# A change to a kernel

A Trainium2 kernel in raw Bass. Each change is traced through the code before it is run; then its result is given, and at the end why.

## The inputs

From the reference program:

~~~python
D_MODEL = 1024
BATCH = 1
SEQ = 4096
DEPTH = 1
CHUNK = 64
HEAD_DIM = 64
A_Q_HEADS = 8
A_KV_HEADS = 2
A_GROUP = A_Q_HEADS // A_KV_HEADS
A_WINDOW = 128
A_BACK_CHUNKS = A_WINDOW // CHUNK - 1
A_WIDTH = A_Q_HEADS * HEAD_DIM
A_KV_WIDTH = A_KV_HEADS * HEAD_DIM
B_HEADS = 8
B_BACK_CHUNKS = 8
B_MAX_REL = 128
B_WIDTH = B_HEADS * HEAD_DIM
N_BRANCHES = 2
ROT_DIM = HEAD_DIM // 4
ROPE_THETA = 500000.0
EPS = 1e-5
NEG_INF = -1e30
IN_SPLITS = [A_WIDTH, A_KV_WIDTH, A_KV_WIDTH, A_WIDTH,
             B_WIDTH, B_WIDTH, B_WIDTH, B_WIDTH,
             D_MODEL, D_MODEL]
IN_TOTAL = int(sum(IN_SPLITS))
kernel_name = "hybrid_swa_sink_chunked_relpos_block"
_drawn_inputs = setup_inputs
def setup_inputs(seed: int = 0) -> dict:
    key = jax.random.key(seed)
    ks = jax.random.split(key, 12)
    f32 = jnp.float32
    x = jax.random.normal(ks[0], (BATCH, SEQ, D_MODEL), f32)
    norm_g = 1.0 + 0.02 * jax.random.normal(ks[1], (DEPTH, D_MODEL), f32)
    w_in = jax.random.normal(ks[2], (DEPTH, D_MODEL, IN_TOTAL), f32) * D_MODEL ** -0.5
    a_sinks = 0.5 * jax.random.normal(ks[3], (DEPTH, A_Q_HEADS), f32)
    b_rel_bias = 0.1 * jax.random.normal(ks[4], (DEPTH, B_HEADS, 2 * B_MAX_REL + 1), f32)
    w_br_a = jax.random.normal(ks[5], (DEPTH, A_WIDTH, D_MODEL), f32) * A_WIDTH ** -0.5
    w_br_b = jax.random.normal(ks[6], (DEPTH, B_WIDTH, D_MODEL), f32) * B_WIDTH ** -0.5
    gate_bias = 0.02 * jax.random.normal(ks[7], (DEPTH, N_BRANCHES, D_MODEL), f32)
    w_out = jax.random.normal(ks[8], (DEPTH, D_MODEL, D_MODEL), f32) * D_MODEL ** -0.5
    final_g = 1.0 + 0.02 * jax.random.normal(ks[9], (D_MODEL,), f32)
    return {"x": x, "norm_g": norm_g, "w_in": w_in, "a_sinks": a_sinks,
            "b_rel_bias": b_rel_bias, "w_br_a": w_br_a, "w_br_b": w_br_b,
            "gate_bias": gate_bias, "w_out": w_out, "final_g": final_g}
def setup_inputs(seed=0):
    import zlib
    import numpy as np
    out = dict(_drawn_inputs(seed))
    spreads = {}
    factors = {'norm_g': 8.0, 'a_sinks': 8.0, 'b_rel_bias': 8.0, 'gate_bias': 8.0, 'final_g': 2.85}
    for name, (base, spread) in spreads.items():
        noise = np.random.default_rng([zlib.crc32(name.encode()), seed]).standard_normal(out[name].shape)
        drawn = base * np.exp(spread * noise) if base else spread * noise
        out[name] = __import__('jax').numpy.asarray(drawn.astype(out[name].dtype))
    for name, factor in factors.items():
        out[name] = (out[name] * factor).astype(out[name].dtype)
    return out
~~~

## The kernel

This version passes the check below. Parts that the changes do not touch are left out, as marked.

~~~python
import concourse.bass as bass
from concourse import mybir
import numpy as np
FP32 = mybir.dt.float32
FP32R = mybir.dt.float32r
BF16 = mybir.dt.bfloat16
ALU = mybir.AluOpType
ACT = mybir.ActivationFunctionType
AX = mybir.AxisListType
P = 128
D = 1024
KT = D // P
SEQ = 4096
BLK = 512
TT = BLK // P
NBLK = SEQ // BLK
HD = 64
HALF_ROT = HD // 8
PAIRS = 4
SETS = 2 * PAIRS
CHUNK = 64
A_KEYS = 2 * P
B_KEYS = 5 * P
B_HALF = B_KEYS // 2
BACK = B_KEYS // P - 1
NEG = -1e30
EPS = 1e-5
SCALE = HD ** -0.5
ORDER = [0, 4, 1, 5, 2, 6, 3, 7]
POS = {s: n for n, s in enumerate(ORDER)}
A_TURNS = [[(0, 0), (1, 0)], [(0, 1), (1, 1)], [(0, 2), (1, 2)], [(0, 3), (1, 3), (0, -1), (1, -1)]]
B_TURNS = [[(0, -1)], [(1, -1)], [(0, 0)], [(1, 0)], [(0, -2)], [(1, -2)], [(0, 1)], [(1, 1)],
           [(0, -3), (1, -3)], [(0, 2), (1, 2)], [(0, -4), (1, -4), (0, 3), (1, 3)]]
A_BURSTS = [[0], [1], [2], [3, -1]]
B_BURSTS = [[-1], [0], [-2], [1], [-3], [2], [-4, 3]]
A_OUT = (0, 1, 1, 0)
B_OUT = (0, 1, 0, 1, 0, 0, 1, 0, 0, 1, 0)
RING = 4
def turns_of(s):
    return A_TURNS if s < PAIRS else B_TURNS
def bursts_of(s):
    return A_BURSTS if s < PAIRS else B_BURSTS
def queries_of(s, j):
    back = 1 if s < PAIRS else BACK
    t0, t1 = max(j, 0), min(TT - 1, j + back)
    return t0, t1 - t0 + 1
def segments(s, u, first):
    out, col = [], 0
    for hh, j in turns_of(s)[u]:
        if first and j < 0:
            continue
        t0, n = queries_of(s, j)
        out.append((hh, j, t0, n, col))
        col += n * P
    assert col <= BLK
    return out
def weight_tiles():
    names = "k0 q0 v0 k4 q4 z0 q1 z4 k5 q5 z1 q2 z5 k6 q6 z2 q3 z6 k7 q7 z3 z7"
    tiles = [("vt", kk) for kk in range(O_TILES)] + [(t[0], int(t[1])) for t in names.split()]
    for d in range(AHEAD):
        tiles += [("ga", d), ("gb", d)]
    for d in range(KT):
        tiles.append(("br", d))
        if d + AHEAD < KT:
            tiles += [("ga", d + AHEAD), ("gb", d + AHEAD)]
    return tiles + [("o", e) for e in range(KT)]
AHEAD = 3
HALVES = 2
O_TILES = KT // HALVES
V_BANK = 1
SQUARED_AT = (4, 5, 8, 10)
SPREAD_AT = 12
BROADCAST_AT = 17
NORMED_AT = 18
TILES = weight_tiles()
NW = len(TILES)
assert NW % 2 == 0 and len(set(TILES)) == NW
O_BANKED = 2
A_BEATS = "T0 F G T1 V0 F H D T2 V1 S0 F E0 T3 V2 F S1 V3 F E1 F F S2 F E2 F F S3 F E3 F"
B_BEATS = "F T0 F G T1 F H D T2 V0 F T3 F T4 V1 S0 F T5 E0 F T6 V2 S1 F T7 E1 F T8 V3 S2 F T9 E2 V4 S3 T10 F E3 V5 F V6"
BEATS_QUARTERS = 12
NORM_AFTER = 4
EARLY = 1
ROW_PARTS = 4
SPLIT_AT = (3, 1)
KEPT = range(PAIRS - 1, SETS)
QUARTERS = 4
def block_plan():
    plan = []
    def tile(name, n):
        i = TILES.index((name, n))
        return [[("mm", i, c)] for c in range(QUARTERS - 1)] + [[("mm", i, QUARTERS - 1), ("job", name, n)]]
    def tiles(first, last):
        return [g for t in TILES[TILES.index(first):TILES.index(last) + 1] for g in tile(*t)]
    q, v, k4 = tile("q", 0), tile("v", 0), tile("k", 4)
    lead = [[("mm", n, c)] for n in range(O_TILES) for c in range(QUARTERS)]
    lead[0] = [("claim_v",), *lead[0]]
    lead[-1] = [*lead[-1], ("v_out",)]
    lead += [*tile("k", 0), q[0], [*q[1], ("rope_in_k", 0)], q[2], [("rope_k", 0), *q[3]],
             v[0], [*v[1], ("rope_in", 0)], v[2], [("rope", 0), *v[3]], [("turn_v", 0), *k4[0]], *k4[1:], *tile("q", 4)]
    for t in range(TT):
        at_ = QUARTERS * O_TILES + 15 + t
        lead[at_] = [("scores", 0, t), *lead[at_], ("exps", 0, t)]
        lead[2 * t + 1] = [*lead[2 * t + 1], ("square", t)]
        lead[2 * t + 7] = [*lead[2 * t + 7], ("finish", t)]
        lead[2 * t + 11] = [*lead[2 * t + 11], ("store", t)]
    for steps in lead:
        plan += steps
    fill = tiles(("z", 0), ("gb", AHEAD - 1))
    first_fill = TILES.index(("z", 0))
    for i in range(first_fill, TILES.index(("gb", AHEAD - 1)) + 1):
        name, s = TILES[i]
        at_ = QUARTERS * (i - first_fill + 1)
        if name == "q" and s < PAIRS:
            fill[at_] = [*fill[at_], ("rope_in", s)]
            fill[at_ + 3] = [("rope", s), *fill[at_ + 3]]
    fill += [[("mm", TILES.index(("br", 0)), 0)], [("mm", TILES.index(("br", 0)), 1), ("job", "ya", 0)]]
    for n, s in enumerate(ORDER):
        nxt = ORDER[n + 1] if n + 1 < SETS else None
        quarters = 0
        for beat in (A_BEATS if s < PAIRS else B_BEATS).split():
            kind, no = beat[0], int(beat[1:] or 0)
            if kind == "F":
                quarters += 1
                steps = fill.pop(0) if fill else []
                plan += steps
                open_ = any(x[0] == "mm" and (x[2] in (1, 2) or TILES[x[1]][0] == "br") for x in steps)
                if quarters >= NORM_AFTER and open_ and ("norm", s) not in plan:
                    plan.append(("norm", s))
            elif kind == "T":
                plan.append(("turn_p", s, no))
            elif kind == "V":
                plan.append(("values", s, no))
            elif kind == "S" and nxt is not None:
                plan.append(("scores", nxt, no))
            elif kind == "E" and nxt is not None:
                plan.append(("exps", nxt, no))
                if no == TT - 1 and nxt in KEPT:
                    plan.append(("keep_k", nxt))
            elif kind == "D":
# ... lines 141 to 200 left out
PLAN = block_plan()
def check_plan():
    assert [step[1] for step in PLAN if step[:1] == ("mm",) and step[2] == 0] == list(range(NW))
USES_ACC = ("job", "turn_v", "norm")
check_plan()
def numbered(steps, kinds):
    return {step: n for n, step in enumerate(s for s in steps if s[0] in kinds)}
BRANCH = (("job", "ya"), ("job", "yb"))
JOB = numbered([s for s in PLAN if s[:2] not in BRANCH], USES_ACC)
NJOB = len(JOB)
def accumulators():
    where, used, tiles, open_ = {}, [0, 0], 0, False
    for step in PLAN:
# ... lines 214 to 225 left out
        elif step in JOB:
# ... lines 227 to 233 left out
WHERE, ON_BANK = accumulators()
ROPE_NO = numbered(PLAN, ("rope_k", "rope"))
NROPE = PAIRS + 1
KEEP_NO = numbered(PLAN, ("keep_k", "keep_v"))
NKEEP = len(KEEP_NO)
NUNIT = 2 * SETS * TT
NTILE = SETS * TT
def turn_table(first):
    no, on = {}, [0, 0]
    for step in PLAN:
        if step[0] == "turn_p" and segments(step[1], step[2], first):
            engine = (A_OUT if step[1] < PAIRS else B_OUT)[step[2]]
            on[engine] += 1
            no[step[1:]] = (len(no), engine, on[engine])
    assert len(no) % RING == 0
    return no, on
FIRST_TURN, FIRST_ON = turn_table(True)
TURN, TURN_ON = turn_table(False)
def turns_for(s, v, first):
    table = FIRST_TURN if first else TURN
    return [(s, u) for u in range(len(turns_of(s)))
            if (s, u) in table and any(j in bursts_of(s)[v] for _, j, *_ in segments(s, u, first))]
def check_ring():
    for first, table in ((True, FIRST_TURN), (False, TURN)):
        done, at_ = {}, {}
        for i, step in enumerate(PLAN):
            if step[0] == "values":
                for turn in turns_for(step[1], step[2], first):
                    done[turn] = i
            elif step[0] == "turn_p":
                at_[step[1:]] = i
        order = list(table)
        for k, turn in enumerate(order):
            assert k < RING or done[order[k - RING]] < at_[turn], (first, turn)
check_ring()
def program(nc, x, x_t, w, near, far, sinks, norm_g, final_g, gate_b, rope_tab, eye, out):
    off = [(nc.sbuf_base + 63) // 64 * 64]
    def at(name, shape, dt, offset):
        return nc.alloc_sbuf_tensor_at(name, shape, dt, offset=offset)
    def sb(name, shape, dt=FP32):
        size = int(np.prod(shape[1:])) * (2 if dt == BF16 else 4)
        here = off[0]
        off[0] += (size + 63) // 64 * 64
        return at(name, shape, dt, here)
    h_hi = sb("h_hi", [P, KT, BLK], FP32R)
    h_lo = sb("h_lo", [P, KT, BLK], FP32R)
# ... lines 280 to 288 left out
    z0 = sb("z0", [P, BLK])
    z1_at = off[0]
    z = [z0, sb("z1", [P, BLK])]
    junk = at("junk", [P, D], BF16, z1_at)
    y_at = off[0]
    y_hi = sb("y_hi", [P, SETS, BLK], FP32R)
    y_lo = sb("y_lo", [P, SETS, BLK], FP32R)
    rows = at("rows", [P, TT, D], FP32, y_at)
    xt = at("xt", [P, KT, BLK], FP32, y_at + 4 * KT * BLK)
    m_at = off[0]
    m_hi = sb("m_hi", [P, KT, BLK], FP32R)
    m_lo = sb("m_lo", [P, KT, BLK], FP32R)
    probs_b = [at(f"probs_b{i}", [P, TT, B_KEYS], FP32, m_at + 4 * TT * B_KEYS * i) for i in range(2)]
    pt_at = m_at + 8 * TT * B_KEYS
    probs_t = [at(f"probs_t{i}", [P, BLK], FP32, pt_at + 4 * BLK * i) for i in range(RING)]
    pa_at = pt_at + 4 * BLK * RING
    assert pa_at + 4 * TT * A_KEYS <= off[0]
    y_lo_at = y_at + 4 * SETS * BLK
    pre = at("pre", [P, BLK], FP32, y_lo_at + 4 * BLK * 3)
    bias = sb("bias", [P, 9, A_KEYS])
    x_in0_at = off[0]
    x_in = [sb("x_in0", [P, D]), at("x_in1", [P, D], FP32, q_at)]
    probs_a = [at("probs_a0", [P, TT, A_KEYS], FP32, pa_at), at("probs_a1", [P, TT, A_KEYS], FP32, x_in0_at)]
    g_in = sb("g_in", [P, KT])
    g_out = sb("g_out", [P, D])
    cs = sb("cs", [P, 2, BLK])
    th = sb("th", [P, 2 * AHEAD, BLK])
    gate = sb("gate", [P, BLK])
    part_at = off[0]
    part = sb("part", [P, BLK])
    turned = at("turned", [P, BLK], FP32, part_at)
    whole_at = off[0]
    whole = sb("whole", [P, BLK])
    spread = at("spread", [P, TT, P], FP32, whole_at)
    ident = sb("ident", [P, P])
    rot = sb("rot", [P, BLK])
    far_sb = sb("far_sb", [P, 8])
    sink_sb = sb("sink_sb", [P, 8])
    gb_raw = sb("gb_raw", [P, 2 * KT])
    gb_half = sb("gb_half", [P, 2 * KT])
    sums = sb("sums", [P, 2, 2 * TT])
    negm = sb("negm", [P, 2, 2 * TT])
    mx = sb("mx", [P, 2])
    esink = sb("esink", [P, 2 * TT])
    den = sb("den", [P, 2 * TT])
    rden = sb("rden", [P, 2 * TT])
    ssq = sb("ssq", [P, 2, TT])
    var = sb("var", [P, 2, TT])
    rstd = sb("rstd", [P, 2, TT])
    mhalf = sb("mhalf", [P, TT])
    assert off[0] <= nc.sbuf_usable_end, (off[0], nc.sbuf_usable_end)
    acc = [nc.alloc_psum_tensor(f"acc{i}", [P, BLK], FP32) for i in range(2)]
    sc = [nc.alloc_psum_tensor(f"sc{i}", [P, 2, BLK], FP32) for i in range(2)]
    ps_pt = nc.alloc_psum_tensor("ps_pt", [P, BLK], FP32)
    ps_o = nc.alloc_psum_tensor("ps_o", [P, BLK], FP32)
# ... lines 344 to 348 left out
    sem = nc.alloc_semaphore
# ... lines 350 to 361 left out
    yb_read = sem("yb_read")
    x_spread = sem("x_spread")
    rstd_turned = sem("rstd_turned")
    xt_in = [sem(f"xt_in{i}") for i in range(2)]
    h_done = sem("h_done")
    o_used = sem("o_used")
    v_used = sem("v_used")
    v_out = [sem("v_out_act"), sem("v_out_dve")]
    o_full = sem("o_full")
    rows_added = sem("rows_added")
    scores_full = sem("scores_full")
    scores_shaped = sem("scores_shaped")
    max_ready = sem("max_ready")
    neg_ready = sem("neg_ready")
    probs_ready = sem("probs_ready")
    pt_full = sem("pt_full")
    pt_out = [sem("pt_out_act"), sem("pt_out_dve")]
    pair_valued = sem("pair_valued")
    rope_swapped = sem("rope_swapped")
    rope_cos = sem("rope_cos")
    rope_sin = sem("rope_sin")
    rope_done = sem("rope_done")
    cs_in = sem("cs_in")
    z_tanh = sem("z_tanh")
    sink_exp = sem("sink_exp")
    den_ready = sem("den_ready")
    rden_ready = sem("rden_ready")
    rows_ready = sem("rows_ready")
    y_whole = sem("y_whole")
    y_hi_done = sem("y_hi_done")
    y_done = sem("y_done")
    m_whole = sem("m_whole")
    m_hi_done = sem("m_hi_done")
    m_done = sem("m_done")
    kept = sem("kept")
    x_came = [sem(f"x_came{i}") for i in range(2)]
    x_ssq = sem("x_ssq")
    x_var = sem("x_var")
    x_rstd = sem("x_rstd")
    x_normed = sem("x_normed")
# ... lines 402 to 408 left out
    pool_waited = sem("pool_waited")
    zeroed = sem("zeroed")
    c_dve = sem("c_dve")
    N_CONSTS = 5
    ADDED = HALVES * TT - O_BANKED
    def x_tile(b, t):
        return rows[:, t, :] if isinstance(b, int) and b == 0 else x_in[t % 2][:, :]
    def xt_part(i):
        return slice(i * (KT // 2), (i + 1) * (KT // 2))
    def half_tile(half):
        return slice(half * (KT // 2) * P, (half + 1) * (KT // 2) * P)
    def split_at(step):
        half = SPLIT_AT.index(step[2])
        return step[1] + 2 - half, half
    def wait_full(eng, b, step):
        eng.wait_ge(acc_full, b * NJOB + (JOB[step] + 1))
    def wait_freed(eng, b, step):
        bank_, k = WHERE[step]
        eng.wait_ge(acc_free[bank_], b * ON_BANK[bank_] + (k + 1))
    def bank(step):
        return acc[WHERE[step][0]]
    def free(step):
        return acc_free[WHERE[step][0]]
    def tile_no(b, s, t):
        return b * NTILE + (POS[s] * TT + t)
    def unit(b, s, t, hh):
        return b * NUNIT + (POS[s] * 2 * TT + 2 * t + hh)
    def score_tile(s, hh, t):
        if s < PAIRS:
            return sc[hh][:, t % 2, 0:A_KEYS]
        return sc[hh][:, :, 0:B_HALF]
    def weights_of(s, hh, t):
        return (probs_a if s < PAIRS else probs_b)[hh][:, t, :]
    def head_no(s, hh):
        return s + PAIRS * hh if s < PAIRS else 2 * (s - PAIRS) + hh
    def a_begin(first, t):
        return P if first and t == 0 else CHUNK
    def wait_tile_loaded(eng, b, n):
        eng.wait_ge(w_in[n % 2], 16 * (b * (NW // 2) + (n // 2 + 1)))
    def early_half(n):
        name, idx = TILES[n]
        return name != "br" and not (name == "o" and idx % O_TILES == O_TILES - 1)
    NEARLY = sum(early_half(n) for n in range(NW))
    def wait_tile_used(eng, b, n, half):
# ... lines 453 to 459 left out
        elif name == "vt":
            eng.wait_ge(v_used, b * O_TILES + (idx + 1))
        elif name == "o":
            part_, kk = divmod(idx, O_TILES)
            if kk == O_TILES - 1:
                eng.wait_ge(o_full, b * (HALVES * TT) + TT * (part_ + 1))
            else:
                eng.wait_ge(o_used, b * (KT - HALVES) + (part_ * (O_TILES - 1) + kk + 1))
        else:
            wait_full(eng, b, ("job", name, idx))
    def wait_rows(eng, b):
        eng.wait_ge(rows_added, (b + 1) * ADDED)
        for t in range(O_BANKED):
            wait_freed(eng, b, ("claim_o", t))
    def turned_by(b, turn):
        if isinstance(b, int) and b == 0:
            return FIRST_TURN[turn][0] + 1
        return b * len(TURN) + (TURN[turn][0] + 1 + len(FIRST_TURN) - len(TURN))
    def turn_wait(eng, b, turn):
        if isinstance(b, int) and b == 0:
            _, engine, n = FIRST_TURN[turn]
            eng.wait_ge(pt_out[engine], n)
        else:
            _, engine, n = TURN[turn]
            eng.wait_ge(pt_out[engine], b * TURN_ON[engine] + (n + FIRST_ON[engine] - TURN_ON[engine]))
    def ring(first, turn):
        return probs_t[(FIRST_TURN if first else TURN)[turn][0] % RING]
    def wait_kept(eng, b, kind, s):
        eng.wait_ge(kept, (b - 1) * NKEEP + (KEEP_NO[(kind, s)] + 1))
    def blocks(eng, body):
        body(0, True, False)
        with eng.Fori(1, NBLK - 1) as b:
            body(b, False, False)
        body(NBLK - 1, False, True)
    blk = nc.Block()
    with blk as block:
        @block.sync
        def _(sp):
            def load_w(b, n):
                if n >= NW:
                    b, n = b + 1, n - NW
                g = b * NW + n
                if not (isinstance(b, int) and g < 2):
                    sp.wait_ge(w_split, 2 * g - 2)
                sp.dma_start(w_raw[n % 2][:, :], w[n]).then_inc(w_in[n % 2], 16)
            def load_x(b, t):
                sp.dma_start(x_in[t % 2][:, :], x[bass.ds(b * BLK + t * P, P), :]).then_inc(x_came[t % 2], 16)
            def load_xt(b, i):
                sp.dma_start(xt[:, xt_part(i), :],
                             x_t[bass.ds(b, 1), :, xt_part(i), :].rearrange("a p k t -> (a p) k t")).then_inc(xt_in[i], 16)
            def load_rows(b, part_):
                c = slice(part_ * (D // ROW_PARTS), (part_ + 1) * (D // ROW_PARTS))
                sp.dma_start(rows[:, :, c],
                             x[bass.ds(b * BLK, BLK), c].rearrange("(t p) d -> p t d", p=P)).then_inc(rows_in[part_], 16)
            def swap(b, step):
                wait_freed(sp, b, step)
                for h0 in (0, HD):
                    for to, src in ((h0, h0 + HALF_ROT), (h0 + HALF_ROT, h0)):
                        sp.dma_start(rot[to:to + HALF_ROT, :], pre[src:src + HALF_ROT, :]).then_inc(rope_swapped, 16)
            def store(b, t):
                sp.wait_ge(o_done, b * TT + (t + 1))
                sp.dma_start(out[bass.ds(b * BLK + t * P, P), :], rows[:, t, :]).then_inc(out_sent, 16)
            for t in range(TT):
                sp.dma_start(rows[:, t, :], x[t * P:(t + 1) * P, :]).then_inc(first_x_in[t], 16)
            sp.dma_start(g_in[:, :], norm_g).then_inc(norm_in, 16)
            sp.dma_start(ident[:, :], eye).then_inc(ident_in, 16)
            load_w(0, 0)
            for i in range(2):
                sp.dma_start(xt[:, xt_part(i), :], x_t[0][:, xt_part(i), :]).then_inc(xt_in[i], 16)
            load_w(0, 1)
            for dst, src in ((g_out[:, :], final_g), (bias[:, 0:8, :], near), (far_sb[:, :], far),
                             (sink_sb[:, :], sinks), (gb_raw[:, :], gate_b)):
                sp.dma_start(dst, src).then_inc(consts_in, 16)
            sp.dma_start(cs[:, :, :], rope_tab[0]).then_inc(cs_in, 16)
            sp.wait_ge(zeroed, 6)
            def body(b, first, last):
                for step in PLAN:
# ... lines 537 to 540 left out
                    elif step == ("scores", ORDER[-1], 0) and not last:
                        sp.wait_ge(rope_done, (b + 1) * NROPE)
                        sp.dma_start(cs[:, :, :], rope_tab[bass.ds(b + 1, 1)].rearrange("a p c t -> (a p) c t")).then_inc(cs_in, 16)
                    elif step[0] == "fetch_x" and not last:
                        t = step[1]
                        if t == 0:
                            sp.wait_ge(y_full, b * (2 * KT) + 2 * KT)
                        elif t >= 2:
                            sp.wait_ge(x_ssq, (b + 1) * TT + (t - 1))
                        load_x(b + 1, t)
                    elif step[0] == "fetch_xt" and not last:
                        load_xt(b + 1, step[1])
                    elif step[0] == "fetch_rows":
                        if step[1] == 0:
                            sp.wait_ge(y_full, b * (2 * KT) + 2 * KT)
                        load_rows(b, step[1])
                    elif step[0] == "store" and not first:
                        store(b - 1, step[1])
            blocks(sp, body)
            for t in range(TT):
                store(NBLK - 1, t)
            sp.wait_ge(out_sent, 16 * TT * NBLK)
        @block.gpsimd
        def _(pool):
            def hold(semaphore, count):
                pool.wait_ge(semaphore, count)
                pool.sem_inc(pool_waited, 1)
            pool.memset(mhalf[:, :], -0.5).then_inc(zeroed, 1)
            pool.memset(k_a[:, 0:P], 0.0).then_inc(zeroed, 1)
            pool.memset(v_a[:, 0, :], 0.0).then_inc(zeroed, 1)
            pool.memset(k_b[:, :, 0:BLK], 0.0).then_inc(zeroed, 1)
            pool.memset(v_b[:, 0:TT, :], 0.0).then_inc(zeroed, 1)
            pool.memset(rot[:, :], 0.0).then_inc(zeroed, 1)
            pool.wait_ge(zeroed, 6)
            def rsqrt(which, t, n, got, got_count, mid, done, count):
                hold(got, got_count)
                pool.tensor_scalar(var[:, which, t:t + n], ssq[:, which, t:t + n], 1.0 / D, EPS,
                                   ALU.mult, ALU.add).then_inc(mid, 1)
                hold(mid, count)
                pool.tensor_tensor(rstd[:, which, t:t + n], var[:, which, t:t + n], mhalf[:, 0:n],
                                   ALU.pow).then_inc(done, 1)
            def rsqrt_x(b):
                rsqrt(0, 0, TT, x_ssq, (b + 1) * TT, x_var, x_rstd, b + 1)
            def rsqrt_row(b, t):
                rsqrt(1, t, 1, o_ssq, b * TT + (t + 1), o_var, o_rstd, b * TT + (t + 1))
            def split_lo(b, n, half):
                if n >= NW:
                    b, n = b + 1, n - NW
                c = half_tile(half)
                pool.wait_ge(w_hi_done, b * (2 * NW) + (2 * n + half + 1))
                pool.tensor_tensor(w_lo[n % 2][:, c], w_raw[n % 2][:, c], w_hi[n % 2][:, c].bitcast(FP32),
                                   ALU.subtract).then_inc(w_split, 1)
            def roped(step):
                return k_a[:, P:P + BLK] if step[0].endswith("_k") else q[POS[step[1]] % 2][:, :]
            rsqrt_x(0)
            for half in range(3):
                split_lo(0, half // 2, half % 2)
            def body(b, first, last):
                for step in PLAN:
                    if step[0] == "mm" and step[2] in SPLIT_AT:
                        n, half = split_at(step)
                        if not (last and n >= NW):
                            split_lo(b, n, half)
                    elif step[0] == "keep_k" and not last:
                        s = step[1]
                        hold(scores_full, tile_no(b, s, TT - 1) + 1)
                        if s < PAIRS:
                            pool.tensor_copy(k_a[:, 0:P], k_a[:, BLK:BLK + P]).then_inc(kept, 1)
                        else:
                            pool.tensor_copy(k_b[:, s - PAIRS, 0:BLK], k_b[:, s - PAIRS, BLK:2 * BLK]).then_inc(kept, 1)
                    elif step[0] == "keep_v" and not last:
                        s = step[1]
                        hold(pair_valued, b * SETS + (POS[s] + 1))
                        if s < PAIRS:
                            pool.tensor_copy(v_a[:, 0, :], v_a[:, TT, :]).then_inc(kept, 1)
                        else:
                            c = (s - PAIRS) * P
                            pool.tensor_copy(v_b[:, 0:TT, c:c + P], v_b[:, TT:2 * TT, c:c + P]).then_inc(kept, 1)
                    elif step[0] in ("rope_in", "rope_in_k"):
                        job_ = ("job", "k" if step[0] == "rope_in_k" else "q", step[1])
                        bank_, k = WHERE[job_]
                        hold(acc_free[bank_], b * ON_BANK[bank_] + (k + 1))
                        if step[0] == "rope_in_k" and not first:
                            hold(kept, (b - 1) * NKEEP + (KEEP_NO[("keep_k", PAIRS - 1)] + 1))
                        pool.wait_ge(cs_in, 16 * (b + 1))
                        pool.tensor_tensor(roped(step), pre[:, :], cs[:, 0, :], ALU.mult).then_inc(rope_cos, 1)
                    elif step[0] in ("rope", "rope_k"):
                        no = ROPE_NO[step]
                        hold(rope_cos, b * NROPE + (no + 1))
                        pool.wait_ge(rope_swapped, b * (64 * NROPE) + 64 * (no + 1))
                        pool.tensor_tensor(rot[:, :], rot[:, :], cs[:, 1, :], ALU.mult).then_inc(rope_sin, 1)
                        pool.wait_ge(rope_sin, b * NROPE + (no + 1))
                        pool.tensor_tensor(roped(step), roped(step), rot[:, :], ALU.add).then_inc(rope_done, 1)
                    elif step[0] == "next_rstd" and not last:
                        rsqrt_x(b + 1)
                    elif step[0] == "finish" and not first:
                        rsqrt_row(b - 1, step[1])
            blocks(pool, body)
            for t in range(TT):
                rsqrt_row(NBLK - 1, t)
        @block.tensor
        def _(pe):
            pe.wait_ge(ident_in, 16)
            def claim(b, step):
                bank_, k = WHERE[step]
                if not (isinstance(b, int) and b == 0 and k == 0):
                    pe.wait_ge(acc_free[bank_], b * ON_BANK[bank_] + k)
            def wait_both(b, *jobs):
                early, late = sorted(jobs, key=lambda j: WHERE[j][1])
                wait_freed(pe, b, late)
                if WHERE[early][0] != WHERE[late][0]:
                    wait_freed(pe, b, early)
            def claim_with(b, step, source):
                claim(b, step)
                if WHERE[source][0] != WHERE[step][0]:
                    wait_freed(pe, b, source)
            def turn_rstd(b):
                pe.wait_ge(x_spread, b + 1)
                if not (isinstance(b, int) and b == 0):
                    pe.wait_ge(rows_added, (b - 1) * ADDED + 1)
                for t in range(TT):
                    mm = pe.transpose(ps_rstd[:, t * P:(t + 1) * P], spread[:, t, :], ident[:, :])
                mm.then_inc(rstd_turned, 1)
            turn_rstd(0)
            pe.wait_ge(zeroed, 6)
            def token_products(b, n, c):
                half, kk = divmod(TILES[n][1], O_TILES)
                closing = kk == O_TILES - 1
                if c % 2 == 0:
                    pe.wait_ge(w_split, b * (2 * NW) + (2 * n + (2 if closing else c // 2 + 1)))
# ... lines 671 to 694 left out
            def value_columns(b, first, n, c):
                kk = TILES[n][1]
                if c % 2 == 0:
                    pe.wait_ge(w_split, b * (2 * NW) + (2 * n + c // 2 + 1))
                    pe.wait_ge(h_done, b * KT + (2 * kk + c // 2 + 1))
                if n == 0 and c == 0 and not first:
                    pe.wait_ge(rows_added, (b - 1) * ADDED + TT)
# ... lines 702 to 746 left out
            def scores(b, first, s, t):
# ... lines 748 to 759 left out
                if t == 0:
                    if a_branch:
                        pe.wait_ge(rope_done, b * NROPE + (s + 2))
                        if not first:
                            wait_kept(pe, b, "keep_k", PAIRS - 1)
# ... lines 765 to 802 left out
            def values(b, first, s, v):
# ... lines 804 to 807 left out
                if js[0] == every[0]:
                    if s < PAIRS:
                        wait_freed(pe, b, ("turn_v", 0))
                    else:
                        for engine in range(2):
                            pe.wait_ge(v_out[engine], (2 - engine) * b + (2 - engine))
                    if not first:
                        wait_kept(pe, b, "keep_v", max(s, PAIRS - 1))
                    if not (first and POS[s] == 0):
                        pe.wait_ge(y_whole, b * SETS + POS[s])
# ... lines 818 to 831 left out
                if js[-1] == every[-1]:
                    mm.then_inc(pair_valued, 1)
            def turn_four(b, step, src):
                for c in range(4):
                    mm = pe.transpose(bank(step)[:, c * P:(c + 1) * P], src[:, c * P:(c + 1) * P], ident[:, :])
                mm.then_inc(acc_full, 1)
# ... lines 838 to 861 left out
        def _(act):
            def split_hi(b, n, half):
                if n >= NW:
                    b, n = b + 1, n - NW
                c = half_tile(half)
                wait_tile_loaded(act, b, n)
                if not (isinstance(b, int) and b == 0 and n < 2):
                    wait_tile_used(act, b, n - 2, half)
                act.activation(w_hi[n % 2][:, c], w_raw[n % 2][:, c], ACT.Copy).then_inc(w_hi_done, 1)
            def square_x(b, t):
                if isinstance(b, int) and b == 0:
                    act.wait_ge(first_x_in[t], 16)
                else:
                    act.wait_ge(x_came[t % 2], 16 * ((b - 1) * (TT // 2) + (t // 2 + 1)))
                if t:
                    act.wait_ge(x_ssq, b * TT + t)
                act.activation(junk[:, :], x_tile(b, t), ACT.Square,
                               accum_out=ssq[:, 0, t:t + 1]).then_inc(x_ssq, 1)
            def square_row(b, t):
                if t == 0:
                    wait_rows(act, b)
                else:
                    act.wait_ge(o_ssq, b * TT + t)
                act.activation(junk[:, :], rows[:, t, :], ACT.Square,
                               accum_out=ssq[:, 1, t:t + 1]).then_inc(o_ssq, 1)
            def h_part(b, k):
                act.wait_ge(x_normed, b * KT + (k + 1))
                act.activation(h_hi[:, k, :], xt[:, k, :], ACT.Copy).then_inc(h_hi_done, 1)
            for t in range(TT):
                square_x(0, t)
            for half in range(2):
                split_hi(0, 0, half)
            for k in range(KT):
                h_part(0, k)
            split_hi(0, 1, 0)
            def job_done(b, first, step):
                name, idx = step[1:]
                ps = bank(step)[:, :]
                wait_full(act, b, step)
                if name in ("k", "q") and idx < PAIRS:
                    no = ROPE_NO[("rope_k" if name == "k" else "rope", idx)]
                    if not (first and no == 0):
                        act.wait_ge(rope_done, b * NROPE + no)
                    act.activation(pre[:, :], ps, ACT.Copy,
                                   scale=SCALE if name == "q" else 1.0).then_inc(free(step), 1)
                elif name == "k":
                    if not first:
                        wait_kept(act, b, "keep_k", idx)
                    act.activation(k_b[:, idx - PAIRS, BLK:2 * BLK], ps, ACT.Copy).then_inc(free(step), 1)
                elif name == "q":
                    act.activation(q[POS[idx] % 2][:, :], ps, ACT.Copy, scale=SCALE).then_inc(free(step), 1)
                elif name == "v":
                    act.activation(turned[:, :], ps, ACT.Copy).then_inc(free(step), 1)
                elif name == "z":
                    act.activation(th[:, 0, :], ps, ACT.Tanh, scale=0.5).then_inc(z_tanh, 1)
                elif name in ("ga", "gb"):
                    i = ("ga", "gb").index(name)
                    if name == "ga" and idx == 0:
                        wait_freed(act, b, ("job", "z", ORDER[-1]))
                    act.activation(th[:, 2 * (idx % AHEAD) + i, :], ps, ACT.Tanh, scale=0.5,
                                   bias=gb_half[:, i * KT + idx:i * KT + idx + 1]).then_inc(free(step), 1)
            def body(b, first, last):
                for step in PLAN:
# ... lines 925 to 929 left out
                    elif kind == "v_out":
                        act.wait_ge(v_used, (b + 1) * O_TILES)
                        if not first:
                            wait_kept(act, b, "keep_v", SETS - 1)
                        for t in (0, 2):
                            act.activation(v_b[:, TT + t, :], ps_v[t], ACT.Copy).then_inc(v_out[0], 1)
                    elif kind == "merge_hi":
                        d = step[1]
                        act.wait_ge(m_whole, b * KT + (d + 1))
                        act.activation(m_hi[:, d, :], whole[:, :], ACT.Copy, scale=0.5).then_inc(m_hi_done, 1)
                    elif kind == "job" and step[1] not in ("ya", "yb"):
                        job_done(b, first, step)
# ... lines 942 to 951 left out
                    elif kind == "turn_p":
                        turn, parts = step[1:], segments(*step[1:], first)
                        if parts and TURN[turn][1] == 0:
                            n = sum(part_[3] for part_ in parts) * P
                            act.wait_ge(pt_full, turned_by(b, turn))
                            act.activation(ring(first, turn)[:, 0:n], ps_pt[:, 0:n], ACT.Copy).then_inc(pt_out[0], 1)
                    elif kind == "sink" and step[1] < PAIRS:
                        s = step[1]
# ... lines 960 to 965 left out
                    elif kind == "gate":
                        s = step[1]
                        act.wait_ge(y_whole, b * SETS + (POS[s] + 1))
                        if s == ORDER[0] and not first:
                            act.wait_ge(out_sent, b * (16 * TT))
                        act.activation(y_hi[:, s, :], whole[:, :], ACT.Copy).then_inc(y_hi_done, 1)
                    elif kind == "next_square" and not last:
                        square_x(b + 1, step[1])
# ... lines 974 to 981 left out
        def _(dve):
            def spread_rstd(b):
                dve.wait_ge(x_rstd, b + 1)
                if not (isinstance(b, int) and b == 0):
                    dve.wait_ge(m_done, b * KT)
                dve.tensor_scalar(spread[:, :, :], rstd[:, 0, :].unsqueeze(2).to_broadcast([P, TT, P]), 1.0, None,
                                  ALU.mult).then_inc(x_spread, 1)
            def norm_x(b, k):
                if k == 0:
                    dve.wait_ge(rstd_turned, b + 1)
                if k % (KT // 2) == 0:
                    dve.wait_ge(xt_in[k // (KT // 2)], 16 * (b + 1))
                dve.scalar_tensor_tensor(out=xt[:, k, :], in0=xt[:, k, :], scalar=g_in[:, k:k + 1],
                                         in1=ps_rstd[:, :], op0=ALU.mult, op1=ALU.mult).then_inc(x_normed, 1)
            def h_rest(b, k):
                dve.wait_ge(h_hi_done, b * KT + (k + 1))
                dve.tensor_tensor(h_lo[:, k, :], xt[:, k, :], h_hi[:, k, :].bitcast(FP32),
                                  ALU.subtract).then_inc(h_done, 1)
            def next_h(b, k):
                norm_x(b, k)
                if k:
                    h_rest(b, k - 1)
                if k == KT - 1:
                    h_rest(b, k)
            def finish(b, t):
                dve.wait_ge(o_rstd, b * TT + (t + 1))
                dve.scalar_tensor_tensor(out=rows[:, t, :], in0=rows[:, t, :], scalar=rstd[:, 1, t:t + 1],
                                         in1=g_out[:, :], op0=ALU.mult, op1=ALU.mult).then_inc(o_done, 1)
            spread_rstd(0)
            dve.wait_ge(norm_in, 16)
            for k in range(KT):
                next_h(0, k)
            dve.wait_ge(consts_in, 16 * N_CONSTS)
            dve.tensor_scalar(gb_half[:, :], gb_raw[:, :], 0.5, None, ALU.mult).then_inc(c_dve, 1)
            for h in range(8):
                dve.tensor_scalar(bias[:, h, :], bias[:, h, :], far_sb[:, h:h + 1], None,
# ... lines 1018 to 1023 left out
            def shape_scores(b, first, s, t, hh):
# ... lines 1025 to 1031 left out
                else:
# ... lines 1033 to 1041 left out
                    tab, dst = bias[:, head_no(s, hh), c:A_KEYS], s_[:, 1, near0 + c:B_HALF]
                dve.tensor_tensor(dst, dst, tab, ALU.add).then_inc(scores_shaped, 1)
            def row_max(b, s, t, hh):
                n, c = POS[s], 2 * t + hh
                nm = negm[:, n % 2, c:c + 1]
                dve.wait_ge(scores_shaped, unit(b, s, t, hh) + 1)
                if s >= PAIRS:
                    dve.tensor_reduce(nm, score_tile(s, hh, t), AX.XY, ALU.max, negate=True).then_inc(neg_ready, 1)
                    return
                head = head_no(s, hh)
                dve.tensor_reduce(mx[:, hh:hh + 1], score_tile(s, hh, t)[:, CHUNK:A_KEYS], AX.X, ALU.max).then_inc(max_ready, 1)
                dve.wait_ge(max_ready, b * (NUNIT // 2) + (n // 2 * 2 * TT + c + 1))
                dve.tensor_scalar(nm, mx[:, hh:hh + 1], sink_sb[:, head:head + 1], -1.0,
                                  ALU.max, ALU.mult).then_inc(neg_ready, 1)
            def job_done(b, first, step):
                name, idx = step[1:]
                if name == "z":
# ... lines 1059 to 1064 left out
                    dve.scalar_tensor_tensor(out=z[n % 2][:, :], in0=th[:, 0, :], scalar=1.0,
                                             in1=bank(step)[:, :],
                                             op0=ALU.add, op1=ALU.mult).then_inc(free(step), 1)
                elif name in ("ya", "yb"):
                    i = ("ya", "yb").index(name)
# ... lines 1070 to 1072 left out
                    dve.scalar_tensor_tensor(out=dst[:, :], in0=th[:, 2 * (idx % AHEAD) + i, :], scalar=1.0,
                                             in1=ps_y[i],
                                             op0=ALU.add, op1=ALU.mult).then_inc((ya_read, yb_read)[i], 1)
                    if i:
                        dve.wait_ge(ya_read, b * KT + (idx + 1))
                        dve.wait_ge(yb_read, b * KT + (idx + 1))
                        dve.tensor_tensor(whole[:, :], part[:, :], gate[:, :], ALU.add).then_inc(m_whole, 1)
            def body(b, first, last):
                for step in PLAN:
# ... lines 1082 to 1100 left out
                    elif kind == "v_out":
                        dve.wait_ge(v_used, (b + 1) * O_TILES)
                        if not first:
                            wait_kept(dve, b, "keep_v", SETS - 1)
                        dve.tensor_copy(v_b[:, TT + 3, :], ps_v[3]).then_inc(free(("claim_v",)), 1)
                        dve.tensor_copy(v_b[:, TT + 1, :], ps_v[1]).then_inc(v_out[1], 1)
                    elif kind == "denominators":
# ... lines 1108 to 1111 left out
                        if s < PAIRS:
                            dve.wait_ge(sink_exp, b * (2 * PAIRS) + (2 * s + 2))
                            dve.tensor_tensor(den[:, :], total, esink[:, :], ALU.add).then_inc(den_ready, 1)
                            dve.wait_ge(den_ready, b * PAIRS + (s + 1))
                            total = den[:, :]
                        dve.reciprocal(rden[:, :], total).then_inc(rden_ready, 1)
                        dve.wait_ge(rden_ready, b * SETS + (n + 1))
                        dve.tensor_scalar(part[:, :].rearrange("p (n c) -> p n c", c=HD),
                                          rden[:, :].unsqueeze(2).to_broadcast([P, 2 * TT, HD]), 0.5, None,
                                          ALU.mult).then_inc(rows_ready, 1)
                    elif kind == "norm":
                        s = step[1]
                        wait_full(dve, b, step)
                        dve.tensor_tensor(gate[:, :], bank(step)[:, :], z[POS[s] % 2][:, :],
                                          ALU.mult).then_inc(free(step), 1)
                    elif kind == "gate":
                        s = step[1]
                        dve.wait_ge(pair_valued, b * SETS + (POS[s] + 1))
                        wait_freed(dve, b, ("norm", s))
                        dve.tensor_tensor(whole[:, :], ps_o[:, :], gate[:, :], ALU.mult).then_inc(y_whole, 1)
                    elif kind == "merge_rest":
                        d = step[1]
                        dve.wait_ge(m_hi_done, b * KT + (d + 1))
                        dve.scalar_tensor_tensor(out=m_lo[:, d, :], in0=whole[:, :], scalar=0.5,
                                                 in1=m_hi[:, d, :].bitcast(FP32),
                                                 op0=ALU.mult, op1=ALU.subtract).then_inc(m_done, 1)
                    elif kind == "gate_rest":
                        s = step[1]
# ... lines 1140 to 1142 left out
                    elif kind == "add_rows":
# ... lines 1144 to 1150 left out
                        dve.tensor_tensor(dst, ps_tok[half][t], dst,
                                          ALU.add).then_inc(free(("claim_o", t)) if banked else rows_added, 1)
                    elif kind == "next_rstd" and not last:
                        spread_rstd(b + 1)
# ... lines 1155 to 1162 left out
    rot = HD // 4
# ... lines 1164 to 1175 left out
def kernel(x, norm_g, w_in, a_sinks, b_rel_bias, w_br_a, w_br_b, gate_bias, w_out, final_g):
# ... lines 1177 to 1183 left out
    def columns(name, n):
        if name in ("ga", "gb"):
            return starts[name] + n * P + np.arange(P)
        if n >= PAIRS:
            return starts[name + "b"] + (n - PAIRS) * P + np.arange(P)
        if name in ("k", "v"):
            return starts[name + "a"] + np.arange(P)
        return starts[name + "a"] + a_ch[n * P:(n + 1) * P]
# ... lines 1192 to 1223 left out
    args = {n: nc.dram_tensor(n, a.shape, mybir.dt.from_np(a.dtype), kind="ExternalInput").ap()
            for n, a in arrays.items()}
    args["out"] = nc.dram_tensor("out", (SEQ, D), FP32, kind="ExternalOutput").ap()
# ... lines 1227 to 1230 left out
~~~

## The check

Each version is built for the chip and then run in the instruction-level simulator with its race detector on. The run must end, and the outputs must be finite and agree with the reference within bounds. A version can fail by a data race, a semaphore race, a deadlock, NaN or inf, wrong values, a read of memory that it has not written, or a refusal by the build. The simulator fills memory that was never written with NaN and refuses most reads of bytes that still belong to an earlier tile.

## Change 1, to the kernel above

~~~diff
--- before.py
+++ after.py
@@ -76,8 +76,8 @@
 NW = len(TILES)
 assert NW % 2 == 0 and len(set(TILES)) == NW
 O_BANKED = 2
-A_BEATS = "T0 F G T1 V0 F H D T2 V1 S0 F E0 T3 V2 F S1 V3 F E1 F F S2 F E2 F F S3 F E3 F"
-B_BEATS = "F T0 F G T1 F H D T2 V0 F T3 F T4 V1 S0 F T5 E0 F T6 V2 S1 F T7 E1 F T8 V3 S2 F T9 E2 V4 S3 T10 F E3 V5 F V6"
+A_BEATS = "T0 F G T1 F H D T2 V0 V1 S0 F E0 T3 F F S1 V2 V3 F E1 F S2 F E2 F F S3 F E3 F"
+B_BEATS = "F T0 F G T1 F H D T2 F T3 F V0 V1 S0 T4 F T5 E0 F T6 V2 S1 F T7 E1 F T8 V3 S2 F T9 E2 V4 S3 T10 F E3 F V5 V6"
 BEATS_QUARTERS = 12
 NORM_AFTER = 4
 EARLY = 1
@@ -96,10 +96,10 @@
     lead = [[("mm", n, c)] for n in range(O_TILES) for c in range(QUARTERS)]
     lead[0] = [("claim_v",), *lead[0]]
     lead[-1] = [*lead[-1], ("v_out",)]
-    lead += [*tile("k", 0), q[0], [*q[1], ("rope_in_k", 0)], q[2], [("rope_k", 0), *q[3]],
-             v[0], [*v[1], ("rope_in", 0)], v[2], [("rope", 0), *v[3]], [("turn_v", 0), *k4[0]], *k4[1:], *tile("q", 4)]
+    lead += [*tile("k", 0), [*q[0], ("rope_in_k", 0)], q[1], [("rope_k", 0), *q[2]], q[3],
+             [*v[0], ("rope_in", 0)], v[1], [("rope", 0), *v[2]], v[3], [("turn_v", 0), *k4[0]], *k4[1:], *tile("q", 4)]
     for t in range(TT):
-        at_ = QUARTERS * O_TILES + 15 + t
+        at_ = QUARTERS * O_TILES + 16 + t
         lead[at_] = [("scores", 0, t), *lead[at_], ("exps", 0, t)]
         lead[2 * t + 1] = [*lead[2 * t + 1], ("square", t)]
         lead[2 * t + 7] = [*lead[2 * t + 7], ("finish", t)]
@@ -304,7 +304,7 @@
     pa_at = pt_at + 4 * BLK * RING
     assert pa_at + 4 * TT * A_KEYS <= off[0]
     y_lo_at = y_at + 4 * SETS * BLK
-    pre = at("pre", [P, BLK], FP32, y_lo_at + 4 * BLK * 3)
+    pre = [at(f"pre{i}", [P, BLK], FP32, y_lo_at + 4 * BLK * n) for i, n in enumerate((3, 6))]
     bias = sb("bias", [P, 9, A_KEYS])
     x_in0_at = off[0]
     x_in = [sb("x_in0", [P, D]), at("x_in1", [P, D], FP32, q_at)]
@@ -321,7 +321,7 @@
     whole = sb("whole", [P, BLK])
     spread = at("spread", [P, TT, P], FP32, whole_at)
     ident = sb("ident", [P, P])
-    rot = sb("rot", [P, BLK])
+    rot = [sb("rot0", [P, BLK]), at("rot1", [P, BLK], FP32, y_lo_at + 4 * BLK * 7)]
     far_sb = sb("far_sb", [P, 8])
     sink_sb = sb("sink_sb", [P, 8])
     gb_raw = sb("gb_raw", [P, 2 * KT])
@@ -380,6 +380,7 @@
     rope_swapped = sem("rope_swapped")
     rope_cos = sem("rope_cos")
     rope_sin = sem("rope_sin")
+    rot_zeroed = sem("rot_zeroed")
     rope_done = sem("rope_done")
     cs_in = sem("cs_in")
     z_tanh = sem("z_tanh")
@@ -512,10 +513,11 @@
                 sp.dma_start(rows[:, :, c],
                              x[bass.ds(b * BLK, BLK), c].rearrange("(t p) d -> p t d", p=P)).then_inc(rows_in[part_], 16)
             def swap(b, step):
+                i = ROPE_NO[("rope_k" if step[1] == "k" else "rope", step[2])] % 2
                 wait_freed(sp, b, step)
                 for h0 in (0, HD):
                     for to, src in ((h0, h0 + HALF_ROT), (h0 + HALF_ROT, h0)):
-                        sp.dma_start(rot[to:to + HALF_ROT, :], pre[src:src + HALF_ROT, :]).then_inc(rope_swapped, 16)
+                        sp.dma_start(rot[i][to:to + HALF_ROT, :], pre[i][src:src + HALF_ROT, :]).then_inc(rope_swapped, 16)
             def store(b, t):
                 sp.wait_ge(o_done, b * TT + (t + 1))
                 sp.dma_start(out[bass.ds(b * BLK + t * P, P), :], rows[:, t, :]).then_inc(out_sent, 16)
@@ -570,7 +572,7 @@
             pool.memset(v_a[:, 0, :], 0.0).then_inc(zeroed, 1)
             pool.memset(k_b[:, :, 0:BLK], 0.0).then_inc(zeroed, 1)
             pool.memset(v_b[:, 0:TT, :], 0.0).then_inc(zeroed, 1)
-            pool.memset(rot[:, :], 0.0).then_inc(zeroed, 1)
+            pool.memset(rot[0][:, :], 0.0).then_inc(zeroed, 1)
             pool.wait_ge(zeroed, 6)
             def rsqrt(which, t, n, got, got_count, mid, done, count):
                 hold(got, got_count)
@@ -601,6 +603,9 @@
                         n, half = split_at(step)
                         if not (last and n >= NW):
                             split_lo(b, n, half)
+                    if step == ("mm", TILES.index(("k", 0)), 0):
+                        hold(h_done, (b + 1) * KT)
+                        pool.memset(rot[1][:, :], 0.0).then_inc(rot_zeroed, 1)
                     elif step[0] == "keep_k" and not last:
                         s = step[1]
                         hold(scores_full, tile_no(b, s, TT - 1) + 1)
@@ -623,14 +628,15 @@
                         if step[0] == "rope_in_k" and not first:
                             hold(kept, (b - 1) * NKEEP + (KEEP_NO[("keep_k", PAIRS - 1)] + 1))
                         pool.wait_ge(cs_in, 16 * (b + 1))
-                        pool.tensor_tensor(roped(step), pre[:, :], cs[:, 0, :], ALU.mult).then_inc(rope_cos, 1)
+                        no = ROPE_NO[(step[0].replace("_in", ""), step[1])]
+                        pool.tensor_tensor(roped(step), pre[no % 2][:, :], cs[:, 0, :], ALU.mult).then_inc(rope_cos, 1)
                     elif step[0] in ("rope", "rope_k"):
                         no = ROPE_NO[step]
                         hold(rope_cos, b * NROPE + (no + 1))
                         pool.wait_ge(rope_swapped, b * (64 * NROPE) + 64 * (no + 1))
-                        pool.tensor_tensor(rot[:, :], rot[:, :], cs[:, 1, :], ALU.mult).then_inc(rope_sin, 1)
+                        pool.tensor_tensor(rot[no % 2][:, :], rot[no % 2][:, :], cs[:, 1, :], ALU.mult).then_inc(rope_sin, 1)
                         pool.wait_ge(rope_sin, b * NROPE + (no + 1))
-                        pool.tensor_tensor(roped(step), roped(step), rot[:, :], ALU.add).then_inc(rope_done, 1)
+                        pool.tensor_tensor(roped(step), roped(step), rot[no % 2][:, :], ALU.add).then_inc(rope_done, 1)
                     elif step[0] == "next_rstd" and not last:
                         rsqrt_x(b + 1)
                     elif step[0] == "finish" and not first:
@@ -900,9 +906,11 @@
                 wait_full(act, b, step)
                 if name in ("k", "q") and idx < PAIRS:
                     no = ROPE_NO[("rope_k" if name == "k" else "rope", idx)]
-                    if not (first and no == 0):
-                        act.wait_ge(rope_done, b * NROPE + no)
-                    act.activation(pre[:, :], ps, ACT.Copy,
+                    if not (first and no < 2):
+                        act.wait_ge(rope_done, b * NROPE + no - 1)
+                    if no == 1:
+                        act.wait_ge(rot_zeroed, b + 1)
+                    act.activation(pre[no % 2][:, :], ps, ACT.Copy,
                                    scale=SCALE if name == "q" else 1.0).then_inc(free(step), 1)
                 elif name == "k":
                     if not first:
~~~

### Trace

1. The diff, in order.
- A_BEATS and B_BEATS: later T/V/F placement. Touches the probs_t ring of 4 and the fill quarters.
- `lead`: rope_in_k, rope_k, rope_in and rope each move one quarter earlier. Scores move from index 31+t to 32+t.
- `pre` becomes two buffers, in y_lo slots 3 and 6.
- `rot` becomes rot0 (own space) and rot1 (y_lo slot 7).
- New semaphore `rot_zeroed`.
- `swap` picks `rot[i]` and `pre[i]` by rope number parity. All swaps still increment `rope_swapped`.
- Pool: memset of rot1 in each block at mm(k0, 0). Rope arithmetic is indexed by parity.
- Act: the wait before writing `pre` drops from `rope_done` no to no-1, and `rot_zeroed` is added at no 1.

2. Do the beats keep their quarter count and the ring? New A has 12 F, new B has 12 F, matching BEATS_QUARTERS. Full table: B T4 and T5 reuse T0 and T1, consumed by V0. T6 and T7 reuse T2 and T3, consumed by V1. T8 and T9 follow V2, which consumed T4 and T5. T10 reuses T6, consumed by V3. The next A turns reuse B T7..T10, consumed by V3..V6. First block: 4 A turns and 6 B turns per pair, so 40 in all, divisible by 4; T9 reuses T2 after V1. In A, V0 and V1 follow T0 and T1, and V2 and V3 follow T3. `check_ring` is satisfied.

3. Lead indices: vt 0-15, k0 16-19, q0 20-23, v0 24-27, k4 28-31, q4 32-35. Scores at 32..35 fit the 36 entries, and "rope" at 26 precedes them. `scores` for s=0 waits `rope_done` 2 in block 0, met by both ropes. Closed.

4. Does changing `if` to a second `if` on Pool break the chain? An mm step runs the split, then tests the new condition and matches none of the elifs. keep_k and the others still match once. The memset is a legal Pool SBUF write. Closed.

5. Memory aliasing. y_lo and xt share 16 KiB; slots 6 and 7 are xt[6] and xt[7]. The memset of rot1 follows `hold(h_done, (b + 1) * KT)`, and h_done comes from `h_rest`, the last reader of each xt slot, after h_hi_done. pre1 is written after the q0 job, whose wait_full follows the vt products waiting h_done up to KT. y_lo[6] and y_lo[7] belong to sets at positions 5 and 7. Set 2's scores (position 4) wait rope_done 4, so ropes 1 and 3, the only users of pre1 and rot1, finish first. Slot 3 (pre0) is protected by set 3's wait on rope_done 5. Closed.

6. Is rot1 initialised? SP writes only rows 0-15 and 64-79; the others need zero. Act waits `rot_zeroed` b+1 before it writes pre1 at no 1, its increment of `free(step)` releases SP's swap, and the memset was complete. Multiplying by cs keeps the zeros for no 3. Closed.

7. Buffer reuse. For no n, Act waits rope_done b*5+n-1, so rope n-2 is complete, and that rope held rope_cos and rope_swapped before its add. pre[n%2] and rot[n%2] are then free. At a block edge, no 0 waits b*5-1, which omits no 4 of the previous block, also parity 0. PE's scores for set 3 waited the full 5 in that block, and job k0's acc_full comes later on PE. Closed.

8. The shared counter. Pool: `pool.wait_ge(rope_swapped, b * (64 * NROPE) + 64 * (no + 1))`. Each swap is four DMAs of 16. In block 0 the wait of rope_k is 64 and swap 0 supplies 64, while swap 1 supplies the next 64 on the same semaphore. Can swap 1 be issued before Pool's wait for 64 has passed? Formerly no: Act wrote `pre` for no 1 only after rope_done 1, which follows that wait.

9. Now Act at no 1 is tested against rope_done 0: in block 0 `if not (first and no < 2)` skips the wait, and in block b it is b*5, met by the previous block. `rot_zeroed` is incremented at mm(4,0), ahead of rope_k in Pool's order, so it orders nothing after that wait.

10. Could weight flow order it indirectly? k0 is tile 4, q0 is tile 5. Pool's order: mm(3,3) splits tile 5 half 0, mm(4,1) tile 5 half 1, mm(4,3) tile 6 half 0, mm(5,1) tile 6 half 1, then rope_k, then mm(5,3) tile 7 half 0. The q0 products need only tile 5, split before rope_k. SP's load of tile 7 waits w_split 12 and of tile 8 waits 14; both are met before rope_k. Only the load of tile 9 (count 16) depends on Pool passing rope_k. Act's printed split_hi waits on loading and earlier use, not on rope_done. The lines that place SP's loads and Act's splits in the plan are partly left out, but nothing printed makes q0's job depend on tile 9. The finish steps at lead 7..13 lie before k0.

11. So swap 1 needs only `wait_freed` of job q0, and its DMAs can be in flight beside swap 0's. The Trainium skill, on why a DMA increments by 16, warns that two DMAs in flight sharing one semaphore let a wait pass before the earlier data has landed, because the later one's engine increments fill the count. Its DMA page also says that two DMAs on one queue are not ordered in completion. The wait for 64 (320b+64 later) can therefore be met by swap 1's increments, and Pool would multiply rot0 too early.

12. Do later pairs share this? q1 is tile 10; its half 0 is split at mm(8,3), after rope 0 in Pool's order, so swap 2 follows the wait for 128. q2 and q3 lie several tiles further, behind further splits in the same way. Only the k0/q0 pair is open, once per block.

13. Values would probably still be right: a tile of products separates the two jobs, likely longer than the small DMAs take. No deadlock appears: the new hold on h_done needs only DVE and Act work already released. Ranking: the unordered increments on `rope_swapped` come first, already in block 0; the data race on rot0 is their consequence. The forecast is a semaphore race.

Verdict before the run: it fails with a semaphore race (chance of passing: 17 in 100).

### Result

The version failed with a semaphore race.

~~~text
SemaphoreRace: SP (I-149) increments semaphore 138:rope_swapped from 64 to 80 and is not ordered after Pool (I-1138)'s wait for it >= 64, which can be met by SP (I-142) (incremented it to 16), SP (I-143) (incremented it to 32), SP (I-144) (incremented it to 48), SP (I-145) (incremented it to 64) and also by SP (I-143) (incremented it to 32), SP (I-144) (incremented it to 48), SP (I-145) (incremented it to 64) and this update: on hardware the wait may pass after either.
~~~

## Trying a fix

Steps 8 to 11 found this. Pool (I-1138) is the wait of `rope_k` for 64; SP (I-142) to (I-145) are swap 0's four DMAs. SP (I-149), from 64 to 80, belongs to swap 1. A repair needs one swap counter for each buffer parity.

~~~diff
--- before.py
+++ after.py
@@ -378,5 +378,5 @@
     pt_out = [sem("pt_out_act"), sem("pt_out_dve")]
     pair_valued = sem("pair_valued")
-    rope_swapped = sem("rope_swapped")
+    rope_swapped = [sem(f"rope_swapped{i}") for i in range(2)]
     rope_cos = sem("rope_cos")
     rope_sin = sem("rope_sin")
@@ -518,5 +518,5 @@
                 for h0 in (0, HD):
                     for to, src in ((h0, h0 + HALF_ROT), (h0 + HALF_ROT, h0)):
-                        sp.dma_start(rot[i][to:to + HALF_ROT, :], pre[i][src:src + HALF_ROT, :]).then_inc(rope_swapped, 16)
+                        sp.dma_start(rot[i][to:to + HALF_ROT, :], pre[i][src:src + HALF_ROT, :]).then_inc(rope_swapped[i], 16)
             def store(b, t):
                 sp.wait_ge(o_done, b * TT + (t + 1))
@@ -634,5 +634,5 @@
                         no = ROPE_NO[step]
                         hold(rope_cos, b * NROPE + (no + 1))
-                        pool.wait_ge(rope_swapped, b * (64 * NROPE) + 64 * (no + 1))
+                        pool.wait_ge(rope_swapped[no % 2], b * (64 * ((NROPE + 1 - no % 2) // 2)) + 64 * (no // 2 + 1))
                         pool.tensor_tensor(rot[no % 2][:, :], rot[no % 2][:, :], cs[:, 1, :], ALU.mult).then_inc(rope_sin, 1)
                         pool.wait_ge(rope_sin, b * NROPE + (no + 1))
~~~

Ropes 0, 2 and 4 add 192 a block to the first counter, ropes 1 and 3 add 128 to the second. Act's wait for `rope_done` at no-1 orders each swap after Pool's wait two ropes back. At a block edge PE's wait for all five ropes before set 3's scores orders swap 0 after rope 4. One more semaphore is used. The remaining risk is a fault in the moved beats or the left-out lines that the early stop hid. Chance of passing: 82 in 100.

The patched version passed the check.

The run confirms that a counter for each parity removes the fault, with the 192 and 128 a block and the weaker threshold at the block edge; the patched version was not run on a chip. It cures the fault and gives up one semaphore but no overlap. "A repair needs one swap counter for each buffer parity" is too strong: before swap 1, an SP wait on `rope_done` for rope 0, or on `rope_swapped` for swap 0's full count, would also order it, at the cost of the overlap between the two swaps. A wait for `rope_cos` at rope 0's count would not do, because Pool raises that count before its wait for 64.

## Why change 1 failed

The rule, from the tools' source: for a wait for at least a count, an increment that the wait did not count is safe when it is ordered after the wait or after the increments that it counted. Before the change, Act's wait for `rope_done` gave the first order.

A chip could be harmed (not run). By the DMA page of the Trainium skill, with 8 partitions k is 8, so the sequencer writes the other 8 increments of each DMA at once. In block 0 that is 32 for swap 0 and 32 for swap 1, which together make 64, and Pool could multiply `rot[0]` before its rows land.

The trace in hindsight. Steps 8 to 11 decided it and hold. Recounted: 12 quarters in each beat string, 40 first-block turns, scores at lead 32 to 35, load thresholds 12, 14 and 16, q1 as tile 10 with half 0 split at mm(8,3). Step 10 leaned on left-out SP and Act placement, and step 13's "Values would probably still be right" was a timing guess that the runs do not settle. The patched version keeps both buffers, the memset and the beats, which settles the doubts about aliasing, ring and deadlock under the check. It also keeps Act's b·5 - 1 for rope 0 after block 0, so step 7's block-edge argument was put to the check as well and passed.

To carry over. When a single buffer filled by DMA becomes two and the wait before refilling is relaxed by one turn, check whether the fills still share one completion semaphore: the old reuse wait may have been all that kept the next fill's increments behind the consumer's wait.
